# A change to a kernel

A Trainium2 kernel in raw Bass. Each change is traced through the code before it is run; then its result is given, and at the end why.

## The inputs

From the reference program:

~~~python
D_MODEL = 1024
BATCH = 1
SEQ = 256
DEPTH = 1
HEAD_DIM = 64
MIX_WIDTH = D_MODEL
ATT_HEADS = 8
GDN_HEADS = 8
ATT_WIDTH = ATT_HEADS * HEAD_DIM
GDN_WIDTH = GDN_HEADS * HEAD_DIM
MOBA_BLOCK = 256
MOBA_TOPK = 3
MOBA_QCHUNK = 32
GDN_CHUNK = 64
CONV_WIDTH = 4
D_FF = 4 * D_MODEL
REL_BUCKETS = 32
REL_MAX_EXACT = 16
REL_MAX_DIST = 128
EPS = 1e-6
IN_SIZES = [ATT_WIDTH, ATT_WIDTH, ATT_WIDTH, 3 * GDN_WIDTH, GDN_WIDTH, GDN_HEADS, GDN_HEADS]
IN_COLS = sum(IN_SIZES)
CONV_WIDTH_2 = D_MODEL
CONV_K = 3
RET_HEADS = 4
RET_QK_DIM = D_MODEL // RET_HEADS
RET_V_DIM = 2 * RET_QK_DIM
RET_QK = RET_HEADS * RET_QK_DIM
RET_V = RET_HEADS * RET_V_DIM
CHUNK = 128
ROPE_BASE = 10000.0
D_FF_2 = -(-8 * D_MODEL // (3 * 256)) * 256
IN_SIZES_2 = (CONV_WIDTH_2, CONV_WIDTH_2, CONV_WIDTH_2, RET_QK, RET_QK, RET_V, RET_V, D_MODEL, D_MODEL)
N_IN = sum(IN_SIZES_2)
_drawn_inputs = setup_inputs
def setup_inputs(seed=0):
    out = dict(first_inputs(seed))
    for name, value in second_inputs(seed + 1).items():
        if name != "x":
            out[name + "_2"] = value
    return out
def setup_inputs(seed=0):
    import zlib
    import numpy as np
    out = dict(_drawn_inputs(seed))
    spreads = {}
    factors = {'g_ret_2': 6.306, 'g_ffn_2': 3.732}
    for name, (base, spread) in spreads.items():
        noise = np.random.default_rng([zlib.crc32(name.encode()), seed]).standard_normal(out[name].shape)
        drawn = base * np.exp(spread * noise) if base else spread * noise
        out[name] = __import__('jax').numpy.asarray(drawn.astype(out[name].dtype))
    for name, factor in factors.items():
        out[name] = (out[name] * factor).astype(out[name].dtype)
    return out
~~~

## The kernel

This version passes the check below. Parts that the changes do not touch are left out, as marked.

~~~python
import math
from contextlib import ExitStack
import numpy as np
import concourse.bass as bass
from concourse import mybir
F32 = mybir.dt.float32
FR = mybir.dt.float32r
ALU = mybir.AluOpType
ACT = mybir.ActivationFunctionType
AXX = mybir.AxisListType.X
EPS = 1e-6
S = 256
# ... lines 13 to 18 left out
def buckets():
    d = np.arange(256)
    large = 16 + (np.log(np.maximum(d, 1).astype(np.float32) / np.float32(16))
# ... lines 22 to 28 stand in the diff
    i = np.arange(128)[:, None]
    j = np.arange(128)[None, :]
    low = (i // (2 * s) == j // (2 * s)) & (i // s % 2 == 1) & (j // s % 2 == 0)
    return (low | (i == j)).astype(np.float32)
def table_gdn():
    i = np.arange(128)[:, None]
    j = np.arange(128)[None, :]
    same = i // BASE == j // BASE
    parts = [(i <= j).astype(np.float32), -(i < j).astype(np.float32), np.ones((128, 128), np.float32),
# ... lines 38 to 65 left out
    b = np.maximum(m - n, 0).astype(np.float32).reshape(128, 512)
    return np.ascontiguousarray(np.concatenate([a, b], 1))
# ... lines 68 to 74 stand in the diff
    for i in range(2, 16):
        u += [("B", "w_up", 256 * i), ("A", "w_down", 2 * (i - 2))]
    u += [("A", "w_down", 28), ("A", "w_down", 30)]
    u += [("C", "w_in_2", 5120, k) for k in (0, 4)]
    for i in range(4):
        u += [("B", "w_in_2", 256 * i), ("B", "w_in_2", 2048 + 256 * i), ("B", "w_in_2", 1024 + 256 * i)]
    for i in range(4):
        u += [("B", "w_in_2", 3072 + 256 * i), ("B", "w_in_2", 4096 + 256 * i)]
# ... lines 83 to 111 left out
class Line:
    def __init__(self, sem):
        self.sem, self.at, self.strict = sem, {}, False
    def begin(self, e):
        self.e, self.n, self.met, self.arrivals = e, 0, {}, {}
    def tick(self, *names):
        self.n += 1
        for name in names:
            self.at[name] = self.n
        return 1
    def mark(self, name):
        self.at[name] = self.n
    def wait_ge(self, by, name):
        value = by.at[name] if self.strict else by.at.get(name, 1)
        if value and self.met.get(by, 0) < value:
            self.met[by] = value
            self.e.wait_ge(by.sem, value)
    def wait_dma(self, sem, value=16):
        if self.arrivals.get(sem, 0) < value:
            self.arrivals[sem] = value
            self.e.wait_ge(sem, value)
# ... lines 133 to 137 left out
def bc(a, n):
    return a.unsqueeze(2).broadcast_to([128, a.shape[1], n])
def rep(a, m):
    return a.unsqueeze(1).broadcast_to([128, m, a.shape[1]])
def cols(c):
    return slice(c * 512, c * 512 + 512)
def heads(a):
    return a.rearrange("p (h n) -> p h n", n=64)
def halves(a):
    return a.rearrange("p (a s) -> p a s", a=2)
# ... lines 148 to 159 left out
def memory(nc, top):
    M = Memory()
    def sb(stack, name, shape, dt=F32):
        return stack.enter_context(nc.sbuf_tensor("t_" + name, shape, dt))
    M.banks = top.enter_context(nc.psum_tensor("banks", [128, 8, 512], F32))
    M.bank = [M.banks[:, i, :] for i in range(8)]
    M.raw = sb(top, "raw", [128, RR, U])
    M.wh = sb(top, "wh", [128, HR, U], FR)
    M.wl = sb(top, "wl", [128, HR, U], FR)
    M.hx = sb(top, "hx", [128, 8, 2, S], FR)
    M.hh, M.hl = M.hx[:, :, 0, :], M.hx[:, :, 1, :]
    M.x = sb(top, "x", [128, 2, D])
    M.xt = sb(top, "xt", [128, 2, D])
    M.ident = sb(top, "ident", [128, 128])
    M.small = sb(top, "small", [128, 256])
    st = M.st = sb(top, "st", [128, 128])
    M.half = sb(top, "half", [128, 128])
    hold = sb(top, "hold", [128, 2048])
    M.wbc = hold[:, 0:1024]
    M.rest = M.wbc.rearrange("p (i n) -> p i n", i=2)
    M.junk, M.junk2 = hold[:, 1024:1536], hold[:, 1536:2048]
    M.ms, M.mp, M.part, M.xpart = st[:, 0:2], st[:, 2:4], st[:, 4:8], st[:, 8:12]
    M.lg, M.sp = st[:, 16:24], st[:, 24:32]
    M.mv, M.rs = st[:, 40:44].rearrange("p (n w) -> p n w", w=2), st[:, 44:46]
    with ExitStack() as p1:
        cin = M.cin = sb(p1, "cin", [128, 12, S + 3])
        cout = M.cout = sb(p1, "cout", [128, 12, S])
        tm = M.tm = sb(p1, "tm", [128, 2, 1536])
        kb = M.kb = sb(p1, "kb", [128, 2, 512])
        M.dU = sb(p1, "dU", [128, 16, 128])
        M.AT = hold[:].rearrange("p (s n) -> p s n", n=128)
        tab = M.tab = sb(p1, "tab", [128, 10, 128])
        gs = M.gs = sb(p1, "gs", [128, 256])
        M.rbc = sb(p1, "rbc", [128, S])[:]
        cin1 = cin[:].rearrange("p a b -> p (a b)")
        cout1 = cout[:].rearrange("p a s -> p (a s)")
        M.ng8 = kb[:, 0, 0:384]
        M.xT = cout1[:, 0:8 * S]
        M.X = cin1[:, 0:1024].rearrange("p (s n) -> p s n", s=16)
        M.sq = cin1[:, 0:2048]
        M.zz = cin1[:, 2048:3072].rearrange("p (t n) -> p t n", t=2)
        M.nearby = M.xt[:].rearrange("p t (s n) -> p (t s) n", n=128)
        M.XT = M.xt[:, 0, :].rearrange("p (s n) -> p s n", n=64)
        fold = tab[:, 7:10, :].rearrange("p a n -> p (a n)")
        M.levels = [fold[:, 64 * l:64 * l + 64] for l in range(len(LEVELS))]
        M.same64, M.eye64 = fold[:, 192:256], fold[:, 256:320]
# ... lines 206 to 212 stand in the diff
        M.sa1, M.eb1, M.sn = gs[:, 0:16], gs[:, 16:32], gs[:, 32:48]
        M.ea, M.beta, M.graw, M.gcum = gs[:, 48:56], gs[:, 56:72], gs[:, 72:88], gs[:, 88:104]
        M.fold = gs[:, 208:224]
        M.eg, M.kdx, M.rn, M.so = gs[:, 104:120], gs[:, 120:136], gs[:, 136:168], gs[:, 176:192]
        M.ab_ = M.ng8[:, 0:128].rearrange("p (s i) -> p s i", i=BASE)
        M.xc = M.ng8[:, 128:256].rearrange("p (s i) -> p s i", i=BASE)
        M.pr = M.ng8[:, 256:384].rearrange("p (s i) -> p s i", i=BASE)
        M.co = M.sq[:, 1024:2048]
        M.Ug = [heads(kb[:, g, :]) for g in range(2)]
        M.zt = cout1[:, 0:1024].rearrange("p (c n) -> p c n", c=2)
        M.vn, M.S1 = tm[:, 1, 0:512], tm[:, 1, 512:768]
        M.o_all = M.sq[:, 0:1024].rearrange("p (c n) -> p c n", c=2)
        M.qs, M.r1 = M.sq[:, 1024:1536], M.sq[:, 1536:2048]
        M.osq = kb[:].rearrange("p c n -> p (c n)")
        with ExitStack() as pa:
            M.qT = sb(pa, "qT", [128, 4, S])
            M.kTa = sb(pa, "kTa", [128, 4, S])
            M.va = sb(pa, "va", [128, 2, 512])
            M.P = sb(pa, "P", [128, 2, 384])
# ... lines 232 to 240 left out
        M.up = sb(p2, "up", [128, 2, 512])
        M.tail = sb(p2, "tail", [128, 2, 512])
        M.rl = sb(p2, "rl", [128, 2, 512])
        M.sqb = sb(p2, "sqb", [128, 2, 512])
        M.mh = sb(p2, "mh", [128, 6, S], FR)
        M.ml = sb(p2, "ml", [128, 6, S], FR)
    with ExitStack() as p3:
        M.ya = sb(p3, "ya", [128, 2, D])
        M.Dm = sb(p3, "Dm", [128, 4, 512])
        M.vv = sb(p3, "vv", [128, 2, 512])
# ... lines 251 to 261 left out
        M.gt = sb(p3, "gt", [128, 4, S])
        M.rt = sb(p3, "rt", [128, 2, 512])
        M.ry = sb(p3, "ry", [128, 4, S])
        M.rh = sb(p3, "rh", [128, 4, S], FR)
        M.rlo = sb(p3, "rlo", [128, 4, S], FR)
        M.sg = sb(p3, "sg", [128, 2, 2, 512])
        M.gh = sb(p3, "gh", [128, 8, S], FR)
        M.gl_ = sb(p3, "gl_", [128, 8, S], FR)
        M.bn = sb(p3, "bn", [128, 2, 8])
    with ExitStack() as p4:
        M.gl = sb(p4, "gl", [128, 2, 512])
        M.gsum = sb(p4, "gsum", [128, 2, 512])
        M.usum = sb(p4, "usum", [128, 2, 512])
        M.gtail = sb(p4, "gtail", [128, 2, 512])
        M.utail = sb(p4, "utail", [128, 2, 512])
        M.fh = sb(p4, "fh", [128, 4, S], FR)
        M.fl = sb(p4, "fl", [128, 4, S], FR)
    return M
def build(nc, A, out):
    with ExitStack() as top:
        M = memory(nc, top)
        PE, AC, DV, PO = (Line(top.enter_context(nc.semaphore(n + "_done"))) for n in ("pe", "act", "dve", "pool"))
        raw_in = [top.enter_context(nc.semaphore(f"raw_in{i}")) for i in range(RR)]
        LD = {n: top.enter_context(nc.semaphore("in_" + n)) for n in (
            "x0", "x1", "small", "ident", "tab", "onehot", "neg", "rbT", "scr", "skew", "post_mix", "post_mlp",
            "dist", "rope", "g_final", "pre", "wab", *(f"T{h}" for h in range(8)), *(f"xT{p}" for p in range(4)),
            *(f"W{i}_{p}" for i, n in PIECES.items() for p in range(n - 1)))}
        s_out = top.enter_context(nc.semaphore("out_written"))
        at = {}
        H, W = (M.hh, M.hl), (M.wh, M.wl)
        bank, st, gs, tab, ident = M.bank, M.st, M.gs, M.tab, M.ident
# ... lines 293 to 297 left out
        def tensor(e):
# ... lines 299 to 301 left out
            def take(tile, b=None):
                if b is None:
                    b = 4 + turn[0] % 4
                    turn[0] += 1
                at[tile] = b
                return b
# ... lines 308 to 310 left out
            def drain(b, by, name):
                free[b] = (by, name)
            def next_unit():
                i = unit[0]
                unit[0] += 1
                return i
            def all_of(by, name):
                return lambda k: q.wait_ge(by, name)
# ... lines 319 to 326 stand in the diff
                opened(b)
                order = [(c, k, n) for c in range(2) for k in range(8) for n in range(3)]
                for n_, (c, k, n) in enumerate(order):
                    w, a = ((0, 0), (0, 1), (1, 0))[n]
                    m = e.matmul(bank[b][:, c * S:c * S + S], W[w][:, h, k * 256 + c * 128:k * 256 + c * 128 + 128],
                                 H[a][:, k, :], start=k == 0 and n == 0, stop=k == 7 and n == 2)
                    if mid and n_ == 23:
                        mid()
                m.then_inc(q.sem, q.tick(tile, ("unit", i)))
                drain(b, by, name)
            def pieced_unit(tile, by, name, mid=None):
                b, i = take(tile), next_unit()
                assert PLAN[i][0] == "B" and i in PIECES, (i, PLAN[i], tile)
# ... lines 340 to 352 left out
                drain(b, by, name)
            def wide_unit(tile, arrived, by, name, mid=None, pair=None):
# ... lines 355 to 359 left out
                assert PLAN[i][0] == "B" and b % 2 == 0, (i, PLAN[i], tile)
# ... lines 361 to 379 left out
                drain(b, by, name)
                drain(b + 1, by, name)
# ... lines 382 to 432 left out
            def c_block(name, arrived, drains, mid=None, banks=(None, None)):
# ... lines 434 to 440 left out
            def constants(n):
                q.wait_ge(PO, "half")
# ... lines 443 to 473 left out
            def gates_unit():
                b = take("ab", 1)
                opened(b)
                q.wait_ge(PO, "wab")
# ... lines 478 to 485 left out
            def bias_row():
# ... lines 487 to 490 left out
                e.matmul(bank[b][0:8, 0:384], M.rb, M.oh, start=True, stop=True).then_inc(q.sem, q.tick("bias"))
                drain(b, DV, "row")
            def roots():
                b = take("roots", 3)
                opened(b)
                q.wait_dma(LD["ident"])
                for t in range(2):
                    q.wait_ge(PO, ("rstd", "in", t))
                    m = e.matmul(bank[b][:, t * 128:t * 128 + 128], M.ms[:, t:t + 1].broadcast_to([128, 128]), ident[:],
                                 start=True, stop=True)
# ... lines 501 to 507 stand in the diff
                for c in range(2):
                    m = e.matmul(bank[b][:, c * 16:c * 16 + 16], M.ab[:, c * 128:c * 128 + 128], M.fold, start=True,
                                 stop=True)
                m.then_inc(q.sem, q.tick("gates"))
                drain(b, DV, "eb")
            def token_major(w):
                for c in range(2):
                    b = take(("tm", w, c), 2 * w + c if w < 2 else None)
# ... lines 516 to 519 left out
                    m.then_inc(q.sem, q.tick(("tm", w, c)))
                    drain(b, AC, ("sq" if w < 2 else "tm", w, c))
            def queries_and_keys():
                token_major(0)
                token_major(1)
# ... lines 525 to 531 stand in the diff
                elif u == 1:
                    gates()
                    roots()
                elif u == 3:
                    b = take("sums")
                    opened(b)
                    q.wait_dma(LD["tab"])
                    q.wait_ge(DV, "graw")
                    e.matmul(bank[b][:, 0:16], M.triu, M.graw, start=True, stop=True)
                    e.matmul(bank[b][:, 16:32], M.ones, M.graw, start=True, stop=True).then_inc(q.sem, q.tick("sums"))
                    drain(b, DV, "kdx0")
                    for g in range(4):
                        b = take(("decay", g), g)
                        opened(b)
                        for i in range(4):
                            s = 4 * g + i
# ... lines 548 to 556 stand in the diff
                    b = take(("kT", c, w))
                    opened(b)
                    q.wait_ge(DV, name)
                    for a in range(4):
# ... lines 561 to 570 stand in the diff
                    r = slice(64 * w, 64 * w + 64)
                    e.matmul(bank[b][:, 0:128], M.qT[r, p, 0:128], M.kTa[r, p, 0:128], start=True, stop=True)
                for w, b in enumerate(bs):
                    r = slice(64 * w, 64 * w + 64)
                    e.matmul(bank[b][:, 128:384], M.qT[r, p, 128:256], M.kTa[r, p, :], start=True,
                             stop=True).then_inc(q.sem, q.tick(("S", 2 * p + w)))
                    drain(b, DV, ("P", 2 * p + w))
# ... lines 578 to 598 left out
            for g in range(0, 8, 2):
                bs = [take(("KQ", g + w), None if g < 4 else g + w - 4) for w in range(2)]
                q.wait_ge(AC, ("kT", 1, 2))
# ... lines 602 to 643 left out
            for l in range(len(LEVELS)):
                for g in range(2):
# ... lines 646 to 652 left out
                    drain(b, DV, ("Ug", l, g))
# ... lines 654 to 663 left out
                for g in range(2):
                    b = take(("R", l, g))
                    opened(b)
                    q.wait_ge(DV, ("Ug", l, g))
# ... lines 668 to 907 left out
            def added_back(t):
                for c in range(2):
                    drain(2 * t + c, DV, ("add", "ffn", t, c))
# ... lines 911 to 956 left out
        def scalar(e):
# ... lines 958 to 960 left out
            def hi(upto):
                while done[0] < min(upto + 1, len(PLAN)):
# ... lines 963 to 968 left out
                    e.copy(M.wh[:, h, :], M.raw[:, r, :]).then_inc(q.sem, q.tick(("hi", i)))
            def next_unit():
                hi(unit[0] + AHEAD)
                unit[0] += 1
            def hi_piece(p, parts):
                i, n = done[0], U // parts
                done[0] += p == parts - 1
                if p < PIECES.get(i, 1) - 1:
                    q.wait_dma(LD[f"W{i}_{p}"])
# ... lines 978 to 981 left out
                e.copy(M.wh[:, i % HR, p * n:p * n + n], M.raw[:, i % RR, p * n:p * n + n]).then_inc(
                    q.sem, q.tick(("hi", i, p), *[("hi", i)] * (p == parts - 1)))
# ... lines 984 to 986 left out
            def square_of(a, o, name):
                q.wait_ge(q, "junk")
                e.activation(M.junk, a, ACT.Square, scale=1.0 / 32, accum_out=o).then_inc(q.sem, q.tick(name, "junk"))
            q.at["junk"] = 0
            def norm_x(g, t):
                norm_half(g, t, 0)
                norm_half(g, t, 1)
            def norm_half(g, t, c):
                q.wait_ge(DV, ("add", g, t, c))
                square_of(M.x[:, t, cols(c)], M.xpart[:, 2 * t + c:2 * t + c + 1], ("xsq", g, t, c))
            def scale_x(g, t):
                q.wait_ge(PO, ("rstd", g, t))
                e.activation(M.xt[:, t, cols(1)], M.x[:, t, cols(1)], ACT.Copy,
                             scale=M.ms[:, t:t + 1]).then_inc(q.sem, q.tick(("xn", g, t, 1)))
            def leading_of_x(g, t, k, w):
# ... lines 1002 to 1005 left out
                e.activation(M.hh[:, k, t * 128:t * 128 + 128], bank[at["turn", g, t, p]][:, c], ACT.Copy,
                             scale=w[:, k:k + 1]).then_inc(q.sem, q.tick(("xh", g, t, k)))
            def between(g, w, taken, dst):
                def squares(t, c):
                    q.wait_ge(PE, (("mix" if g == "mlp" else "mlp"), t, c))
                    if (t, c) == (1, 1):
                        q.wait_ge(DV, ("m", g, t, c))
                    square_of(bank[2 * t + c][:], M.part[:, 2 * t + c:2 * t + c + 1], ("psq", g, t, c))
# ... lines 1014 to 1026 left out
                for t in range(2):
                    q.wait_ge(PE, ("first", g, t))
                    e.copy(dst[:, t, :], bank[at["first", g, t]][:]).then_inc(q.sem, q.tick(taken(t)))
# ... lines 1030 to 1032 left out
            def leading_of_tokens(*ks):
                for k in ks:
                    q.wait_dma(LD["pre"])
                    q.wait_dma(LD[f"xT{k // 2}"])
                    e.activation(M.hh[:, k, :], M.xT[:, k * S:k * S + S], ACT.Copy,
                                 scale=par("pre_mix")[:, k:k + 1]).then_inc(q.sem, q.tick(("xh", "in", k)))
# ... lines 1039 to 1043 left out
                hi_piece(p, 4)
            q.wait_ge(PE, "ab")
# ... lines 1046 to 1052 stand in the diff
            hi_halves()
            cw = par("conv1").rearrange("p (a k) -> p a k", k=4)
            def silu_of(u):
                q.wait_ge(DV, ("tap", 2 * u + 1, 3))
                o = M.cout[:, 2 * u:2 * u + 2, :]
                e.activation(o, o, ACT.Silu).then_inc(q.sem, q.tick(("silu", u)))
            def token_major(w):
                for c in range(2):
                    b = at["tm", w, c]
                    q.wait_ge(PE, ("tm", w, c))
                    e.copy(M.tm[:, c, w * 512:w * 512 + 512], bank[b][:]).then_inc(q.sem, q.tick(("tm", w, c)))
                    if w < 2:
# ... lines 1065 to 1067 left out
                        e.activation(M.sq[:, o:o + 512], bank[b][:], ACT.Square).then_inc(
                            q.sem, q.tick(("sq", w, c)))
            for u in range(6):
# ... lines 1071 to 1074 left out
                elif u == 0:
                    q.wait_ge(DV, "sn0")
                    e.activation(M.sn, M.sn, ACT.Exp).then_inc(q.sem, q.tick("sn1"))
                    q.wait_ge(DV, "eb")
                    e.activation(M.eb1, M.eb1, ACT.Exp, scale=-1.0).then_inc(q.sem, q.tick("eb1"))
                    q.wait_dma(LD["small"])
# ... lines 1081 to 1102 stand in the diff
                    q.wait_ge(DV, "gc")
# ... lines 1104 to 1116 stand in the diff
            for c in range(2):
# ... lines 1118 to 1131 stand in the diff
                nm, sm = (gs[:, 192 + 4 * (h % 4) + a:194 + 4 * (h % 4) + a] for a in (0, 2))
                q.wait_ge(DV, ("nm", h))
                for i, (lo, hi_) in enumerate(((0, 128), (128, 384))):
                    e.activation(M.Ps[h % 4][:, lo:hi_], M.Ps[h % 4][:, lo:hi_], ACT.Exp, bias=nm[:, i:i + 1],
                                 accum_out=sm[:, i:i + 1]).then_inc(q.sem, q.tick(("exp", h)))
            def att_turn(p):
                for h in (2 * p, 2 * p + 1):
# ... lines 1139 to 1141 left out
                    e.copy(M.PTs[h % 4], bank[at["Pt", h]][:, 0:384]).then_inc(q.sem, q.tick(("PT", h)))
            def att_out(p):
                q.wait_ge(PE, ("PV", p))
                q.wait_ge(PE, "w_in read")
                e.copy(M.hh[:, p, :], bank[3][:, 0:256]).then_inc(q.sem, q.tick(("oh", p)))
            for i in range(2):
                q.wait_ge(PE, ("co", i))
                e.copy(M.co[:, i * 512:i * 512 + 512], bank[i][:]).then_inc(q.sem, q.tick(("co", i)))
# ... lines 1150 to 1152 left out
            for c in range(2):
                q.wait_ge(PE, ("va", c))
                e.activation(M.va[:, c, :], bank[at["va", c]][:], ACT.Copy,
                             scale=M.ms[:, c:c + 1]).then_inc(q.sem, q.tick(("va", c)))
# ... lines 1157 to 1159 left out
            for g in range(2):
                q.wait_ge(PE, ("Xt", g))
                e.copy(M.X[:, 8 * g:8 * g + 8, :], heads(bank[at["Xt", g]][:])).then_inc(q.sem, q.tick(("X", 0, g)))
                att_exp(2 + g)
            att_out(0)
            for l in range(len(LEVELS)):
                if l:
                    for g in range(2):
                        q.wait_ge(PE, ("Xi", l, g))
                        e.copy(M.XT[:, 8 * g:8 * g + 8, :], heads(bank[at["Xi", l, g]][:])).then_inc(
# ... lines 1170 to 1173 left out
                for g in range(2):
                    q.wait_ge(PE, ("R", l, g))
                    e.copy(dst[:, 8 * g:8 * g + 8, :], heads(bank[at["R", l, g]][:])).then_inc(
# ... lines 1177 to 1183 left out
            def first_half(c):
# ... lines 1185 to 1187 left out
                e.copy(M.vn[0:64, :], bank[at["v", c]][0:64, :]).then_inc(q.sem, q.tick(("y1", c)))
            def second_half(c):
                q.wait_ge(PE, ("vm", c))
                e.copy(M.vn[64:128, :], bank[at["v", c]][64:128, :]).then_inc(q.sem, q.tick(("v", c)))
# ... lines 1192 to 1198 left out
            e.copy(M.S1, bank[at["s1"]][:, 0:256]).then_inc(q.sem, q.tick("s1"))
            def gated_norm(c, name):
                q.wait_ge(DV, name)
                e.activation(M.osq[:, c * 512:c * 512 + 512], M.o_all[:, c, :], ACT.Square,
                             scale=0.125).then_inc(q.sem, q.tick(("osq", c)))
            def turn_y(c):
                q.wait_ge(PE, ("ty", c))
                e.copy(M.hh[:, 4:8, c * 128:c * 128 + 128], quarters(bank[at["ty", c]][:])).then_inc(
# ... lines 1207 to 1218 left out
            def tail(i):
# ... lines 1220 to 1223 left out
                e.copy(halves(M.tail[:, q_, :]), both(M.banks, at["f", i], 1)).then_inc(q.sem, q.tick(("tail", i)))
            def leading(i):
# ... lines 1226 to 1229 left out
                e.copy(M.mh[:, 2 * r:2 * r + 2, :].rearrange("p a s -> p (a s)"), M.sqb[:, q_, :]).then_inc(
                    q.sem, q.tick(("mh", i)))
            for i in range(2, 16):
# ... lines 1233 to 1239 left out
                if i == 9:
                    q.wait_ge(DV, "sp0")
                    e.activation(M.sp, M.sp, ACT.Exp).then_inc(q.sem, q.tick("sp1"))
                    q.wait_ge(q, "sp1")
                    e.activation(M.sp, M.sp, ACT.Ln, bias=1.0).then_inc(q.sem, q.tick("sp2"))
# ... lines 1245 to 1251 left out
            def rest(tile, seen):
# ... lines 1253 to 1257 left out
                e.copy(halves(M.rest[:, s, :]), both(M.banks, at[tile], 1)).then_inc(q.sem, q.tick((tile, "rest")))
            for i in range(4):
# ... lines 1260 to 1266 left out
                e.copy(M.yh[:, 2 * i:2 * i + 2, :], M.cv[:, i % 2]).then_inc(q.sem, q.tick(("cyh", i)))
# ... lines 1268 to 1354 left out
            for by in (PE, DV, PO):
                q.wait_ge(by, "ffn")
            for i in range(11):
# ... lines 1358 to 1362 left out
                e.copy(halves(M.gtail[:, q_, :]), both(M.banks, at["fg", i], 1)).then_inc(q.sem, q.tick(("gtail", i)))
# ... lines 1364 to 1367 left out
                e.copy(halves(M.utail[:, q_, :]), both(M.banks, at["fu", i], 1)).then_inc(q.sem, q.tick(("utail", i)))
# ... lines 1369 to 1371 left out
                e.copy(M.fh[:, 2 * q_:2 * q_ + 2, :].rearrange("p a s -> p (a s)"), M.gl[:, q_, :]).then_inc(
# ... lines 1373 to 1377 left out
            for t in range(2):
                norm_x("out", t)
                q.wait_ge(DV, ("xg", t, 0))
                q.wait_ge(PO, ("rstd", "out", t))
                e.activation(M.xt[:, t, 0:384], M.xt[:, t, 0:384], ACT.Copy, scale=M.ms[:, t:t + 1]).then_inc(
                    q.sem, q.tick(("out", t)))
            assert done[0] == len(PLAN)
        def vector(e):
# ... lines 1386 to 1388 left out
            def lo(upto):
                while done[0] < min(upto + 1, len(PLAN)):
# ... lines 1391 to 1395 left out
                    e.tensor_tensor(M.wl[:, h, :], M.raw[:, r, :], M.wh[:, h, :].bitcast(F32),
                                    ALU.subtract).then_inc(q.sem, q.tick(("lo", i)))
            def next_unit():
                lo(unit[0] + AHEAD)
                unit[0] += 1
            def lo_piece(p, parts):
                i, n = done[0], U // parts
                done[0] += p == parts - 1
                if p < PIECES.get(i, 1) - 1:
                    q.wait_dma(LD[f"W{i}_{p}"])
# ... lines 1406 to 1409 left out
                e.tensor_tensor(M.wl[:, i % HR, a], M.raw[:, i % RR, a], M.wh[:, i % HR, a].bitcast(F32),
                                ALU.subtract).then_inc(q.sem, q.tick(("lo", i, p), *[("lo", i)] * (p == parts - 1)))
            def tt(o, a, b, op, *names):
                return e.tensor_tensor(o, a, b, op).then_inc(q.sem, q.tick(*names))
            def ts(o, a, s1, s2, op0, op1, *names):
                if op1 is None:
                    return e.tensor_scalar(o, a, s1, None, op0).then_inc(q.sem, q.tick(*names))
                return e.tensor_scalar(o, a, s1, s2, op0, op1).then_inc(q.sem, q.tick(*names))
            def stt(o, a, s, b, op0, op1, *names):
                return e.scalar_tensor_tensor(out=o, in0=a, scalar=s, in1=b, op0=op0,
                                              op1=op1).then_inc(q.sem, q.tick(*names))
            def norm_x(g, t):
                q.wait_ge(AC, ("xsq", g, t, 1))
                stt(M.ms[:, t:t + 1], M.xpart[:, 2 * t:2 * t + 1], EPS, M.xpart[:, 2 * t + 1:2 * t + 2], ALU.add,
                    ALU.add, ("ms", g, t))
            def scale_x(g, t):
                q.wait_ge(PO, ("rstd", g, t))
# ... lines 1427 to 1447 left out
            def post_half(g, t, c):
                q.wait_ge(PO, ("post", g, t))
# ... lines 1450 to 1473 left out
            def trailing_of_tokens(*ks):
                for k in ks:
                    q.wait_dma(LD["pre"])
                    q.wait_dma(LD[f"xT{k // 2}"])
# ... lines 1478 to 1499 stand in the diff
            lo_piece(0, 2)
            lo_piece(1, 2)
            cw = par("conv1").rearrange("p (a k) -> p a k", k=4)
            rq, rk = (M.rn.rearrange("p (c w h) -> p c w h", c=2, w=2)[:, :, w, :] for w in range(2))
            q.wait_ge(PE, "gates")
            q.wait_dma(LD["small"])
            pv = halves(bank[at["gates"]][:, 0:32])
            for c in range(2):
                q.wait_ge(PO, ("rstd", "in", c))
                stt(M.sa[:, c, :], pv[:, c, 0:8], M.ms[:, c:c + 1], par("dt_bias"), ALU.mult, ALU.add, "sa")
            for c in range(2):
                ts(M.eb[:, c, :], pv[:, c, 8:16], M.ms[:, c:c + 1], None, ALU.mult, None, "eb")
            q.wait_ge(q, "sa")
            stt(M.sn, M.sa1, -1.0, M.sa1, ALU.mult, ALU.min, "sn0")
# ... lines 1514 to 1521 stand in the diff
            q.wait_ge(PE, "bias")
            q.wait_dma(LD["onehot"])
# ... lines 1524 to 1530 stand in the diff
                    q.wait_ge(q, "eb2")
                    e.reciprocal(M.beta, M.eb1).then_inc(q.sem, q.tick("beta"))
                    q.wait_ge(AC, "sn2")
                    stt(M.sn, M.sa1, 0.0, M.sn, ALU.max, ALU.add, "sn3")
                    q.wait_ge(q, "sn3")
# ... lines 1536 to 1550 stand in the diff
                        q.wait_ge(AC if k == 1 else q, ("tap", a, k - 1))
                        stt(M.cout[:, a, :], M.cin[:, a, k:k + S], cw[:, a, k:k + 1], M.cout[:, a, :], ALU.mult,
                            ALU.add, ("tap", a, k))
                if u == 3:
                    q.wait_ge(PE, "sums")
                    b = at["sums"]
# ... lines 1557 to 1569 stand in the diff
                q.wait_ge(AC, ("tm", 1, c))
                tt(heads(M.tm[:, c, 512:1024]), heads(M.tm[:, c, 512:1024]), bc(rk[:, c, :], 64), ALU.mult, ("nk", c))
                q.wait_ge(q, ("nk", c))
                tt(heads(M.kb[:, c, :]), heads(M.tm[:, c, 512:1024]), bc(M.beta[:, 8 * c:8 * c + 8], 64), ALU.mult,
                   ("kb", c))
# ... lines 1575 to 1584 stand in the diff
                P = M.Ps[h % 4]
                q.wait_ge(PE, ("S", h))
# ... lines 1587 to 1593 stand in the diff
                q.wait_ge(q, ("nm0", h))
                ts(nm, nm, -1.0, None, ALU.mult, None, ("nm", h))
            def att_norm(h):
                sm = gs[:, 194 + 4 * (h % 4):196 + 4 * (h % 4)]
# ... lines 1598 to 1600 left out
                for i, (l, r) in enumerate(((0, 128), (128, 384))):
# ... lines 1602 to 1614 left out
            q.wait_ge(q, ("AT", 7))
            tt(M.nearby, M.AT, rep(M.near, 16), ALU.mult, "near")
            q.wait_ge(q, "near")
# ... lines 1618 to 1622 left out
            q.wait_ge(q, "ab_")
# ... lines 1624 to 1634 left out
            e.tensor_copy(M.xc, rep(M.delta, 16)).then_inc(q.sem, q.tick(("xc0", 0)))
# ... lines 1636 to 1673 left out
            for which, dst in enumerate((M.r1, M.qs)):
# ... lines 1675 to 1678 left out
                if which == 0:
                    q.wait_ge(q, ("onto", 0, 1))
                    q.wait_ge(PO, ("vb", 1))
                    tt(M.r1, M.tm[:, 1, 1024:1536], M.r1, ALU.subtract, "r1")
            next_unit()
            def gated_norm(c):
                o, so = M.o_all[:, c, :], M.so[:, c * 8:c * 8 + 8]
                q.wait_ge(AC, ("osq", c))
                e.tensor_reduce(so, heads(M.osq[:, c * 512:c * 512 + 512]), AXX, ALU.add).then_inc(
# ... lines 1688 to 1694 left out
                q.wait_ge(PO, ("so", c))
                tt(heads(o), heads(o), bc(so, 64), ALU.mult, ("on", c))
                q.wait_ge(q, ("on", c))
                q.wait_ge(PO, ("zw", 1))
# ... lines 1699 to 1838 left out
            for h in range(4):
# ... lines 1840 to 1872 left out
                for u in range(2):
                    q.wait_ge(PE, ("rtt", h, u))
                    q.wait_ge(PO, ("gt", h, 3))
# ... lines 1876 to 1928 left out
            for by in (PE, AC, PO):
                q.wait_ge(by, "ffn")
# ... lines 1931 to 1950 left out
            for t in range(2):
                for c in range(2):
# ... lines 1953 to 1956 left out
                    q.wait_ge(q, ("add", "out", t, c))
                    tt(M.xt[:, t, cols(c)], d, M.wbc[:, cols(c)], ALU.mult, ("xg", t, c))
                norm_x("out", t)
                q.wait_ge(PO, ("rstd", "out", t))
# ... lines 1961 to 1963 left out
        def gpsimd(e):
            q = PO
            q.begin(e)
            def tt(o, a, b, op, *names):
                return e.tensor_tensor(o, a, b, op).then_inc(q.sem, q.tick(*names))
# ... lines 1969 to 1971 left out
            def rstd(g, t):
                q.wait_ge(DV, ("ms", g, t))
                root(M.ms[:, t:t + 1], ("rstd", g, t))
            def load_T(h):
                skew, dst = A["skew"], M.Ts[h % 4]
                q.wait_dma(LD["skew"])
                if h >= 4:
                    q.wait_ge(DV, ("P", h - 4))
                e.dma_start(dst[:, 128:384], bass.AP(skew.tensor, h * 128 * 384 + 127,
                                                     [[383, 128], [1, 256]])).then_inc(LD[f"T{h}"], 16)
                e.dma_start(dst[:, 0:128], bass.AP(skew.tensor, h * 128 * 384 + 255,
                                                   [[383, 128], [1, 128]])).then_inc(LD[f"T{h}"], 16)
            e.memset(M.half[:], -0.5).then_inc(q.sem, q.tick("half"))
            e.memset(M.cin[:, :, 0:3], 0.0).then_inc(q.sem, q.tick("pad"))
# ... lines 1986 to 1990 left out
            o = M.wab.rearrange("p (k j) -> p k j", k=8)
            tt(o, o, bc(par("pre_mix"), 32), ALU.mult, "wab")
# ... lines 1993 to 2018 stand in the diff
                o = heads(M.tm[:, c, 1024:1536])
# ... lines 2020 to 2042 stand in the diff
            for c in range(2):
                q.wait_ge(DV, ("so1", c))
# ... lines 2045 to 2054 left out
            for by in (PE, AC, DV):
                q.wait_ge(by, "mix2")
# ... lines 2057 to 2066 left out
            for by in (PE, AC, DV):
                q.wait_ge(by, "conv done")
# ... lines 2069 to 2079 left out
            for by in (PE, AC, DV):
                q.wait_ge(by, "ffn")
# ... lines 2082 to 2084 left out
        def sync(e):
# ... lines 2086 to 2115 left out
            for t in range(2):
                for by, a in ((AC, slice(0, 384)), (DV, slice(384, 1024))):
                    q.wait_ge(by, ("out", t))
# ... lines 2119 to 2173 left out
~~~

## The check

Each version is built for the chip and then run in the instruction-level simulator with its race detector on. The run must end, and the outputs must be finite and agree with the reference within bounds. A version can fail by a data race, a semaphore race, a deadlock, NaN or inf, wrong values, a read of memory that it has not written, or a refusal by the build. The simulator fills memory that was never written with NaN and refuses most reads of bytes that still belong to an earlier tile.

## Change 1, to the kernel above

~~~diff
--- before.py
+++ after.py
@@ -22,7 +22,6 @@
                   / np.float32(math.log(128 / 16)) * np.float32(16)).astype(np.int32)
     return np.where(d < 16, d, np.minimum(large, 31))
 PIECES = {0: 4, 1: 4, 2: 2, 3: 2}
-BY_VECTOR = (0, 5)
 BASE = 8
 LEVELS = (8, 16, 32)
 def level_mask(s):
@@ -68,7 +67,7 @@
 def plan():
     u = [("B", "w_in", 1536 + 256 * i) for i in range(6)]
     u += [("C", "w_in", 3072, k) for k in (0, 4)]
-    u += [("B", "w_in", 256 * i) for i in range(4)]
+    u += [("B", "w_in", 256 * i) for i in (2, 3, 0, 1)]
     u += [("C", "w_in", 1024, k) for k in (0, 4)]
     u += [("A", "w_out", 2 * k) for k in range(4)]
     u += [("C", "w_up", 0, k) for k in (0, 4)]
@@ -206,7 +205,8 @@
         M.kT = cout1[:, 0:1024].rearrange("p (j s) -> p j s", j=4)
         M.kq = cout1[:, 1024:3072].rearrange("p (j c w n) -> p j c w n", j=4, c=2, w=2)
         M.kd = tm[:, 0, 0:512]
-        M.triu, M.nstrict, M.ones, M.near, M.same, delta, M.cap = (tab[:, i, :] for i in range(7))
+        M.triu, M.nstrict, M.ones, M.near, M.same, delta, _ = (tab[:, i, :] for i in range(7))
+        M.ngc = gs[:, 224:240]
         M.delta = delta[:, 0:BASE]
         M.ab = M.dU[:, 0:2, :].rearrange("p a n -> p (a n)")
         M.sa, M.eb = (gs[:, i:i + 16].rearrange("p (c h) -> p c h", c=2) for i in (0, 16))
@@ -319,8 +319,8 @@
             def transpose(o, i):
                 q.wait_dma(LD["ident"])
                 return e.transpose(o, i, ident[:])
-            def b_unit(tile, by, name, mid=None):
-                b, i = take(tile), next_unit()
+            def b_unit(tile, by, name, mid=None, to=None):
+                b, i = take(tile, to), next_unit()
                 assert PLAN[i][0] == "B", (i, PLAN[i], tile)
                 h = i % HR
                 q.wait_ge(DV, ("lo", i))
@@ -501,7 +501,7 @@
                 m.then_inc(q.sem, q.tick("roots"))
                 drain(b, AC, "rbc")
             def gates():
-                b = take("gates", 2)
+                b = take("gates")
                 opened(b)
                 q.wait_ge(AC, "ab")
                 q.wait_ge(DV, "fold")
@@ -525,7 +525,7 @@
             constants(8)
             for u in range(6):
                 at_unit = pieced_unit if u < 4 else b_unit
-                at_unit(("conv", u), *((DV, ("cin", u, 1)) if u in BY_VECTOR else (AC, ("cq", u))),
+                at_unit(("conv", u), DV, ("cin", u),
                         mid=bias_row if u == 2 else queries_and_keys if u == 5 else None)
                 if u == 0:
                     gates_unit()
@@ -548,9 +548,9 @@
                             m = e.matmul(bank[b][:, i * 128:i * 128 + 128],
                                          M.graw[:, s:s + 1].broadcast_to([128, 128]), M.triu, start=True, stop=True)
                         m.then_inc(q.sem, q.tick(("decay", g)))
-                        drain(b, DV, ("dU", g))
+                        drain(b, AC, ("dexp", g))
             c_block("z", x_in, [(AC, ("zz", t)) for t in range(2)], lambda: token_major(2))
-            b_unit(("qk", 0), AC, ("qk", 0))
+            b_unit(("qk", 0), DV, ("qk", 0), to=0)
             for c in range(2):
                 for w, (src, name) in enumerate(((M.tm[:, c, 512:1024], ("nk", c)), (M.kb[:, c, :], ("kb", c)),
                                                  (M.tm[:, c, 0:512], ("nq", c)))):
@@ -561,10 +561,11 @@
                         m = transpose(bank[b][:, a * 128:a * 128 + 128], src[:, a * 128:a * 128 + 128])
                     m.then_inc(q.sem, q.tick(("kT", c, w)))
                     drain(b, AC, ("kT", c, w))
-            b_unit(("qk", 1), AC, ("qk", 1))
+            b_unit(("qk", 1), DV, ("qk", 1), to=1)
             def att_scores(p):
                 bs = [take(("S", 2 * p + w)) for w in range(2)]
-                q.wait_ge(PO, ("qs", 2 + p // 2))
+                q.wait_ge(DV, ("qk", 1))
+                q.wait_ge(AC, ("qk", 3))
                 for b in bs:
                     opened(b)
                 for w, b in enumerate(bs):
@@ -1046,7 +1047,9 @@
             e.copy(M.ab, bank[at["ab"]][:, 0:S]).then_inc(q.sem, q.tick("ab"))
             for t in range(2):
                 q.wait_dma(LD[f"x{t}"])
-                square_of(M.x[:, t, cols(1)], M.xpart[:, 2 * t + 1:2 * t + 2], ("xsq", "in", t, 1))
+                q.wait_ge(q, "junk")
+                e.activation(M.AT[:, 8:16, :].rearrange("p s n -> p (s n)"), M.x[:, t, :], ACT.Square, scale=1.0 / 32,
+                             accum_out=M.xpart[:, t:t + 1]).then_inc(q.sem, q.tick(("xsq", t), "junk"))
             hi_halves()
             q.wait_ge(PE, "roots")
             e.copy(M.rbc, bank[at["roots"]][:, 0:S]).then_inc(q.sem, q.tick("rbc"))
@@ -1081,22 +1084,10 @@
                     e.activation(M.ea, par("A_log"), ACT.Exp).then_inc(q.sem, q.tick("ea"))
                     q.wait_ge(q, "sn1")
                     e.activation(M.sn, M.sn, ACT.Ln, bias=1.0).then_inc(q.sem, q.tick("sn2"))
-                if u in BY_VECTOR:
-                    by = DV
-                else:
-                    by = PO
-                    q.wait_ge(PE, ("conv", u))
-                    e.copy(M.cin[:, 2 * u:2 * u + 2, 3:], halves(bank[at["conv", u]][:])).then_inc(
-                        q.sem, q.tick(("cq", u)))
-                if u > 2:
-                    if u == 3:
-                        silu_of(0)
-                        silu_of(1)
-                    silu_of(u - 1)
+                q.wait_ge(DV, ("cin", u))
                 q.wait_ge(PO, "pad")
                 for i in range(2):
                     a = 2 * u + i
-                    q.wait_ge(by, ("cin", u, i))
                     e.activation(M.cout[:, a, :], M.cin[:, a, 0:S], ACT.Copy,
                                  scale=cw[:, a, 0:1]).then_inc(q.sem, q.tick(("tap", a, 0)))
                 if u == 3:
@@ -1104,13 +1095,27 @@
                     e.activation(M.eg, M.gcum, ACT.Exp).then_inc(q.sem, q.tick("eg"))
                     q.wait_ge(DV, "kdx0")
                     e.activation(M.kdx, M.kdx, ACT.Exp).then_inc(q.sem, q.tick("kdx"))
+                    q.wait_ge(DV, "ngc")
+                    for g in range(4):
+                        b = at["decay", g]
+                        q.wait_ge(PE, ("decay", g))
+                        for i in range(4):
+                            s = 4 * g + i
+                            e.activation(M.dU[:, s, :], bank[b][:, i * 128:i * 128 + 128], ACT.Exp,
+                                         bias=M.ngc[:, s:s + 1]).then_inc(q.sem, q.tick(("dexp", g)))
+                    silu_of(0)
+                    silu_of(1)
+                elif u == 4:
+                    silu_of(2)
+                    silu_of(3)
                 elif u == 5:
+                    silu_of(4)
                     silu_of(5)
             def qk(u):
                 next_unit()
                 q.wait_ge(PE, ("qk", u))
-                e.activation((M.qT, M.kTa)[u // 2][:, 2 * (u % 2):2 * (u % 2) + 2, :], halves(bank[at["qk", u]][:]),
-                             ACT.Copy, scale=(0.125, 1.0)[u // 2]).then_inc(q.sem, q.tick(("qk", u)))
+                e.activation(M.qT[:, 2 * (u % 2):2 * (u % 2) + 2, :], halves(bank[at["qk", u]][:]), ACT.Copy,
+                             scale=0.125).then_inc(q.sem, q.tick(("qk", u)))
             next_unit()
             token_major(2)
             next_unit()
@@ -1118,14 +1123,12 @@
                 q.wait_ge(PE, ("z", c))
                 q.wait_ge(PO, ("rstd", "in", c))
                 e.activation(M.zz[:, c, :], bank[at["z", c]][:], ACT.Silu, scale=M.ms[:, c:c + 1]).then_inc(q.sem, q.tick(("zz", c)))
-            q.wait_ge(DV, ("dU", 3))
-            e.activation(M.dU[:], M.dU[:], ACT.Exp).then_inc(q.sem, q.tick("dexp"))
-            qk(0)
+            next_unit()
             for c in range(2):
                 for w, dst in enumerate((M.kT[:, :, c * 128:c * 128 + 128], M.kq[:, :, c, 0, :], M.kq[:, :, c, 1, :])):
                     q.wait_ge(PE, ("kT", c, w))
                     e.copy(dst, quarters(bank[at["kT", c, w]][:])).then_inc(q.sem, q.tick(("kT", c, w)))
-            qk(1)
+            next_unit()
             qk(2)
             qk(3)
             def att_exp(h):
@@ -1478,22 +1481,14 @@
                     q.wait_ge(AC, ("xh", "in", k))
                     stt(M.hl[:, k, :], M.xT[:, k * S:k * S + S], par("pre_mix")[:, k:k + 1],
                         M.hh[:, k, :].bitcast(F32), ALU.mult, ALU.subtract, ("xl", "in", k))
-            def squares(t):
-                q.wait_dma(LD[f"x{t}"])
-                if t:
-                    q.wait_ge(q, ("xsq", "in", 0, 0))
-                e.scalar_tensor_tensor(out=M.junk2, in0=M.x[:, t, cols(0)], scalar=1.0 / 1024, in1=M.x[:, t, cols(0)],
-                                       op0=ALU.mult, op1=ALU.mult, accum_out=M.xpart[:, 2 * t:2 * t + 1]).then_inc(
-                                           q.sem, q.tick(("xsq", "in", t, 0)))
-                q.wait_ge(q, ("xsq", "in", t, 0))
-                norm_x("in", t)
             for p in range(4):
                 trailing_of_tokens(2 * p, 2 * p + 1)
                 lo_piece(p, 4)
             for p in range(4):
                 lo_piece(p, 4)
-            squares(0)
-            squares(1)
+            for t in range(2):
+                q.wait_ge(AC, ("xsq", t))
+                ts(M.ms[:, t:t + 1], M.xpart[:, t:t + 1], EPS, None, ALU.add, None, ("ms", "in", t))
             q.wait_dma(LD["ident"])
             e.tensor_reduce(M.fold, ident[:].rearrange("p (g j) -> p j g", g=4)[:, 16:32, :], AXX, ALU.add).then_inc(
                 q.sem, q.tick("fold"))
@@ -1514,8 +1509,7 @@
             def scaled(u):
                 q.wait_ge(PE, ("conv", u))
                 q.wait_ge(AC, "rbc")
-                tt(M.cin[:, 2 * u:2 * u + 2, 3:], halves(bank[at["conv", u]][:]), rep(M.rbc, 2), ALU.mult,
-                   ("cin", u, 0), ("cin", u, 1))
+                tt(M.cin[:, 2 * u:2 * u + 2, 3:], halves(bank[at["conv", u]][:]), rep(M.rbc, 2), ALU.mult, ("cin", u))
             scaled(0)
             lo_piece(0, 2)
             lo_piece(1, 2)
@@ -1524,7 +1518,10 @@
             q.wait_dma(LD["neg"])
             tt(M.rrow, bank[at["bias"]][0:8, 0:384], M.ng, ALU.add, "row")
             for u in range(6):
-                next_unit()
+                if u:
+                    scaled(u)
+                if u < 5:
+                    next_unit()
                 if u == 0:
                     q.wait_ge(AC, "eb1")
                     ts(M.eb1, M.eb1, 1.0, None, ALU.add, None, "eb2")
@@ -1536,15 +1533,6 @@
                     q.wait_ge(AC, "ea")
                     stt(M.graw.rearrange("p (c h) -> p c h", c=2), M.sn.rearrange("p (c h) -> p c h", c=2), -1.0,
                         rep(M.ea, 2), ALU.mult, ALU.mult, "graw")
-                elif u == 5:
-                    scaled(5)
-                    for c in range(2):
-                        for w in range(2):
-                            q.wait_ge(AC, ("sq", w, c))
-                    e.tensor_reduce(M.rn, heads(M.sq), AXX, ALU.add).then_inc(q.sem, q.tick("rn0"))
-                    q.wait_ge(q, "rn0")
-                    ts(rq, rq, EPS, 64.0, ALU.add, ALU.mult, "rn1")
-                    ts(rk, rk, EPS, None, ALU.add, None, "rn1")
                 for k in range(1, 4):
                     for i in range(2):
                         a = 2 * u + i
@@ -1557,13 +1545,20 @@
                     e.tensor_copy(M.gcum, bank[b][:, 0:16]).then_inc(q.sem, q.tick("gc"))
                     q.wait_ge(q, "gc")
                     tt(M.kdx, bank[b][:, 16:32], M.gcum, ALU.subtract, "kdx0")
+                    ts(M.ngc, M.gcum, -1.0, None, ALU.mult, None, "ngc")
+                elif u == 4:
                     for g in range(4):
-                        b = at["decay", g]
-                        q.wait_ge(PE, ("decay", g))
-                        for i in range(4):
-                            s = 4 * g + i
-                            stt(M.dU[:, s, :], bank[b][:, i * 128:i * 128 + 128], M.gcum[:, s:s + 1], M.cap,
-                                ALU.subtract, ALU.min, ("dU", g))
+                        q.wait_ge(AC, ("dexp", g))
+                    tt(M.dU[:], M.dU[:], rep(M.triu, 16), ALU.min, "dU")
+                elif u == 5:
+                    next_unit()
+                    for c in range(2):
+                        for w in range(2):
+                            q.wait_ge(AC, ("sq", w, c))
+                    e.tensor_reduce(M.rn, heads(M.sq), AXX, ALU.add).then_inc(q.sem, q.tick("rn0"))
+                    q.wait_ge(q, "rn0")
+                    ts(rq, rq, EPS, 64.0, ALU.add, ALU.mult, "rn1")
+                    ts(rk, rk, EPS, None, ALU.add, None, "rn1")
             next_unit()
             q.wait_ge(PO, "rn")
             for c in range(2):
@@ -1575,10 +1570,15 @@
             next_unit()
             for c in range(2):
                 tt(heads(M.tm[:, c, 0:512]), heads(M.tm[:, c, 0:512]), bc(rq[:, c, :], 64), ALU.mult, ("nq", c))
-            q.wait_ge(AC, "dexp")
+            def keys(u):
+                q.wait_ge(PE, ("qk", u))
+                tt(M.kTa[:, 2 * u:2 * u + 2, :], halves(bank[at["qk", u]][:]), rep(M.rbc, 2), ALU.mult, ("qk", u))
+            keys(0)
+            q.wait_ge(q, "dU")
             tt(M.AT, M.dU[:], rep(M.nstrict, 16), ALU.mult, "dS")
             next_unit()
             next_unit()
+            keys(1)
             def att_scores(h):
                 nm = gs[:, 192 + 4 * (h % 4):194 + 4 * (h % 4)]
                 parts = ((0, 128), (128, 384))
@@ -1587,7 +1587,9 @@
                 if h >= 4:
                     q.wait_ge(PE, ("Pt", h - 4))
                 q.wait_dma(LD[f"T{h}"], 32)
-                tt(P, bank[at["S", h]][:, 0:384], M.Ts[h % 4], ALU.add, ("P", h))
+                for i, (l, r) in enumerate(parts):
+                    stt(P[:, l:r], bank[at["S", h]][:, l:r], M.ms[:, i:i + 1], M.Ts[h % 4][:, l:r], ALU.mult, ALU.add,
+                        ("P", h))
                 q.wait_ge(q, ("P", h))
                 for i, (l, r) in enumerate(parts):
                     e.tensor_reduce(nm[:, i:i + 1], P[:, l:r], AXX, ALU.max).then_inc(q.sem, q.tick(("nm0", h)))
@@ -1993,26 +1995,12 @@
             rstd("in", 0)
             rstd("in", 1)
             e.dma_start(tab[:], A["tab"].rearrange("p (a n) -> p a n", n=128)).then_inc(LD["tab"], 16)
-            def scaled_sums(u):
-                for i in range(2):
-                    o = M.cin[:, 2 * u + i, 3:]
-                    q.wait_ge(AC, ("cq", u))
-                    q.wait_ge(AC, "rbc")
-                    tt(o, o, M.rbc, ALU.mult, ("cin", u, i))
-            scaled_sums(1)
             q.wait_ge(DV, "row")
             e.dma_start(A["scr"], M.rrow).then_inc(LD["scr"], 16)
-            scaled_sums(2)
             q.wait_dma(LD["scr"])
             e.dma_start(A["skew"], bass.AP(A["scr"].tensor, 0, [[384, 8], [0, 128], [1, 384]])).then_inc(LD["skew"], 16)
-            scaled_sums(3)
-            scaled_sums(4)
             load_T(0)
             load_T(1)
-            def scaled(u):
-                o = (M.qT, M.kTa)[u // 2][:, 2 * (u % 2):2 * (u % 2) + 2, :]
-                q.wait_ge(AC, ("qk", u))
-                tt(o, o, rep(M.rbc, 2), ALU.mult, ("qs", u))
             q.wait_ge(DV, "rn1")
             root(M.rn, "rn")
             for c in range(2):
@@ -2020,23 +2008,18 @@
                 q.wait_ge(AC, ("tm", 2, c))
                 q.wait_ge(DV, "beta")
                 tt(o, o, bc(M.beta[:, 8 * c:8 * c + 8], 64), ALU.mult, ("vb", c))
+            q.wait_ge(AC, ("kT", 1, 2))
+            q.wait_ge(AC, "kdx")
+            tt(heads(M.kd), heads(M.tm[:, 0, 512:1024]), bc(M.kdx[:, 0:8], 64), ALU.mult, "kd")
+            q.wait_ge(DV, "ab_")
+            for h in range(2, 8):
+                load_T(h)
+            q.wait_ge(DV, ("Ug", 2, 1))
             for c in range(2):
                 z = heads(M.zz[:, c, :])
                 q.wait_ge(AC, ("zz", c))
                 q.wait_dma(LD["small"])
                 tt(z, z, rep(par("gdn_w"), 8), ALU.mult, ("zw", c))
-            scaled(0)
-            q.wait_ge(AC, ("kT", 1, 2))
-            q.wait_ge(AC, "kdx")
-            tt(heads(M.kd), heads(M.tm[:, 0, 512:1024]), bc(M.kdx[:, 0:8], 64), ALU.mult, "kd")
-            scaled(1)
-            scaled(2)
-            q.wait_ge(DV, "ab_")
-            load_T(2)
-            load_T(3)
-            scaled(3)
-            for h in range(4, 8):
-                load_T(h)
             for by in (PE, AC, DV):
                 q.wait_ge(by, "attention")
             e.dma_start(M.wbc, A["post_mix"].partition_broadcast(128)).then_inc(LD["post_mix"], 16)
~~~

### Trace

1. Hunks in order.
- `BY_VECTOR` goes.
- `plan()` permutes the four `w_in` B units to columns 512, 768, 0, 256.
- `M.cap` becomes `_`; `M.ngc = gs[:, 224:240]` is new.
- `b_unit` gains `to`; `gates` leaves bank 2 for the rotation over banks 4 to 7.
- The conv drains become `(DV, ("cin", u))`, the decay drains `(AC, ("dexp", g))`.
- `qk` 0 and 1 go to banks 0 and 1, drained by DV. `att_scores` waits on DV `("qk", 1)` and AC `("qk", 3)`.
- ACT: whole-row squares into `M.AT[:, 8:16]`, no conv copies, sixteen biased exps, a new silu order, `qk` 0 and 1 reduced to `next_unit()`.
- DV: `squares` goes; `scaled(u)` runs for every u; `ngc`, a min with `triu`, `keys(0/1)` and a score add scaled by `ms`.
- Pool: `scaled_sums` and `scaled` go, the `load_T` calls move, `zw` waits for `("Ug", 2, 1)`.

2. Permuted plan. Units 8 and 9 now load columns 512 and 768, the keys; units 10 and 11 load the queries. `keys(u)` writes `M.kTa[:, 2u:2u+2, :]` for u = 0, 1. ACT `qk(2)`, `qk(3)` write `M.qT[:, 0:2]`, `M.qT[:, 2:4]` with scale 0.125. Each head pair lands in its slot, and the unit totals stay equal: ACT trades `qk(0)` and `qk(1)` for two `next_unit()` calls, while DV moves its u = 5 call behind `scaled(5)`.

3. Is the query norm still applied? The keys get `rbc` along tokens. The query side has `M.ms[:, i:i + 1]` in the score add: columns 0:128 hold queries 0..127 (i = 0), columns 128:384 hold queries 128..255 (i = 1), matching the two matmuls. Bias `T` is added after the scaling. The operands are one PSUM tensor, one SBUF tensor and one SBUF pointer, within the PSUM page's limit of one PSUM tensor input. The value is the same up to rounding. Both writes tick `("P", h)`, and the bank's drain uses the later tick.

4. Input squares. The row of 1024 goes to hold columns 1024:2048, formerly `junk` and `junk2`. Scale 1/32 squared is 1/1024, so `xpart[:, t]` is the mean. t = 0 skips the wait (`at["junk"] = 0`); t = 1 waits for t = 0's tick. DV waits for `("xsq", t)` before `ms`, and Pool's `rstd` waits for `ms`. `AT` gets its next printed write from `dS`, long after.

5. Conv loop by hand. DV `scaled(0)` waits for `rbc`, which comes from `roots`, which needs `rstd`, `ms` and the squares; ACT issues `ab` and the squares first, so no cycle appears. At u = 1, `scaled(1)` waits for conv 1. At u = 3, conv 3 needs `lo` 3, and `next_unit()` at u = 0, 1, 2 has reached 2 + AHEAD. At u = 5, conv 5 needs `lo` 5, covered by 4 + AHEAD. AHEAD of 1 suffices. ACT waits for `("cin", u)` before tap 0, and DV taps wait for ACT tap 0, so DV's own write to `cin` is ordered by semaphores. The pad columns are covered by ACT's wait on `pad`.

6. Does conv 5's mid stall? `queries_and_keys` needs silu of units 0 to 3. These are issued at u = 3 and u = 4, whereas ACT's wait on `("cin", 5)` comes at u = 5. `silu_of(3)` waits for tap (7, 3), issued by DV at u = 3. This closes. ACT's squares into `sq` cover `cin1` up to 2048 (rows 0 to 7), and those taps finished before silu 3. `zz` follows silu 5, hence tap (11, 3).

7. Rotation. conv 0 = 4, conv 1 = 5, gates = 6, conv 2 = 7; bias may take one more in left-out lines. Each later rotating tile waits for one four takes back. conv 3 waits for cin 0 or cin 1, and DV issues both before needing conv 3. The decay tiles in banks 0, 1 and 3 wait for earlier tiles; `tm` then waits for `dexp`, issued by ACT at u = 3. `qk` 0 on bank 0 waits for `("sq", 0, 0)`, `qk` 1 on bank 1 for `("sq", 0, 1)`. The later rotation shifts by one; `wide_unit` asserts `b % 2 == 0`, but how it picks b is left out.

8. Decay. PSUM holds G[j] on column j; the bias `-G[i]` gives exp(G[j] − G[i]). `ngc` is ticked before ACT's wait, after DV waited for `gc`. `M.ab` aliases dU rows 0 and 1; ACT waits for `("decay", g)`, a later PE tick than the gates matmuls, and matmuls complete in order. DV waits for all four `dexp`, then takes min with `triu`: for i <= j the value is at most 1 apart from rounding and survives; for i > j it becomes 0. The arrival of `tab` reaches DV through PE's wait and `dexp`. `dS` waits for `dU`.

9. Overflow question. For i > j the exponent is positive and may pass 88, giving inf. min(inf, 0) is 0, and the `nstrict` multiply sees only finite values, so no NaN follows. Whether the drawn decays reach inf cannot be computed from the printed inputs. The stated check requires finite outputs, which hold.

10. `keys(0)` waits for unit 8. DV has issued eight `next_unit` calls, enough for `lo` 8 with AHEAD of 1. The `kT` transposes need `nk`, `kb` and `nq`, all issued before `keys(0)`. `att_scores` waits for `("qk", 3)`; were pair 0's scores issued before unit `qk` 3 on PE, this would hang. Lines 578 to 598 are left out. ACT's printed stream drains `qk(3)` before the `co` copies, with no exp printed ahead of it.

11. Pool. `load_T(0)` and `load_T(1)` now follow the skew DMA directly. Their start depends on `row`, hence on PE's bias and everything before it; the place of `Ts` is left out. `load_T(4)` to `load_T(7)` wait for P 0..3. The wait for `("Ug", 2, 1)` exists, since LEVELS has three entries. The later Pool products `so` and `zw` that DV is seen to want come in the gated norm, after the levels. `kd` still waits for `("kT", 1, 2)`. In gs, columns 224:240 clear fold (208:224) and the statistics (192:208).

12. Weighing. No printed line yields a fault. The riskiest new access is the exp written over `dU`, closed by `q.wait_ge(AC, ("dexp", g))` and the min with `triu`. Residual doubt sits in an intermediate inf, the order of `qk` 3 against the first scores, and the shifted rotation. The forecast is a pass.

Verdict before the run: it passes the check (chance of passing: 73 in 100).

### Result

The version produced NaN or inf.

~~~text
NonfiniteError: dt.float32@banks_set+384:[[4096, 128], [1, 128]]_acted has 506 nonfinite elements, 3.08837890625%
~~~

## Trying a fix

Step 9 foresaw this fault but allowed the inf: `banks_set+384` is bank 0, i = 3, g = 0, so s = 3; its biased `ACT.Exp` gives 506 nonfinite values of 16384. A repair must bound the exponent before `Exp`; all sixteen slices need it, and ACT can supply it.

~~~diff
--- before.py
+++ after.py
@@ -207,5 +207,4 @@
         M.kd = tm[:, 0, 0:512]
         M.triu, M.nstrict, M.ones, M.near, M.same, delta, _ = (tab[:, i, :] for i in range(7))
-        M.ngc = gs[:, 224:240]
         M.delta = delta[:, 0:BASE]
         M.ab = M.dU[:, 0:2, :].rearrange("p a n -> p (a n)")
@@ -1096,5 +1095,4 @@
                     q.wait_ge(DV, "kdx0")
                     e.activation(M.kdx, M.kdx, ACT.Exp).then_inc(q.sem, q.tick("kdx"))
-                    q.wait_ge(DV, "ngc")
                     for g in range(4):
                         b = at["decay", g]
@@ -1102,6 +1100,9 @@
                         for i in range(4):
                             s = 4 * g + i
-                            e.activation(M.dU[:, s, :], bank[b][:, i * 128:i * 128 + 128], ACT.Exp,
-                                         bias=M.ngc[:, s:s + 1]).then_inc(q.sem, q.tick(("dexp", g)))
+                            e.activation(M.dU[:, s, :], bank[b][:, i * 128:i * 128 + 128], ACT.Relu, scale=-1.0,
+                                         bias=M.gcum[:, s:s + 1]).then_inc(q.sem, q.tick(("drop", g)))
+                        q.wait_ge(q, ("drop", g))
+                        e.activation(M.dU[:, 4 * g:4 * g + 4, :], M.dU[:, 4 * g:4 * g + 4, :], ACT.Exp,
+                                     scale=-1.0).then_inc(q.sem, q.tick(("dexp", g)))
                     silu_of(0)
                     silu_of(1)
@@ -1546,5 +1547,4 @@
                     q.wait_ge(q, "gc")
                     tt(M.kdx, bank[b][:, 16:32], M.gcum, ALU.subtract, "kdx0")
-                    ts(M.ngc, M.gcum, -1.0, None, ALU.mult, None, "ngc")
                 elif u == 4:
                     for g in range(4):
~~~

`Relu` of G[i] − G[j] is never negative, so `Exp` with scale -1.0 stays within 0 and 1. For i <= j the decay is unchanged; for i > j the result is 1, which the min with `triu` turns into 0. ACT already waits for `gc`, and a wait on `drop` orders the exp in place. The new risk is small; a fault hidden so far in the left-out score order, the rotation or the earlier `load_T` calls weighs more. Chance of passing: 71 in 100.

The patched version passed the check.

The run confirms that the bounded exponent meets the check; the patched version was not run on a chip. The patch cures the overflow itself: `Relu` bounds the argument and the min with `triu` still masks it. It gives up the one-pass exponential: ACT now runs a second activation per group, behind a wait on `drop`. The subtract and min on DV before the exp, as in the kernel before the change, would be another place.

## Why change 1 failed

The deciding rule comes from the message: an activation result is checked as it is made, so the later `ALU.min` with `triu` runs too late. In the kernel before the change, `M.cap` with `ALU.min` bounded the argument before the exp.

By the code's arithmetic a chip would likely lose nothing (not run): if the overflowing exp writes +inf or a large finite value, the min with 0 makes it 0.

The trace in hindsight. Step 9 went wrong. It asked the right question, saw that "the exponent is positive and may pass 88, giving inf", and closed it with "The stated check requires finite outputs, which hold". Only the kernel's outputs were considered, although the check also lists "NaN or inf" as a failure of its own. It was assumed that an intermediate value goes unexamined.

The printed diff pointed at the danger: the old code applied its min before `ACT.Exp`, and the change moved the min behind it. The drawn decays were not printed as numbers, so the overflow could not be proved. Yet a sum of up to 127 decay steps without a bound, in sixteen slots, made it the leading risk, where step 12 ranked it as residual doubt beside queue order. Step 12 also called the exp over `dU` closed by the semaphore wait and the min with `triu`; neither bounds the value that the exp itself writes, so "No printed line yields a fault" was false.

Step 8's algebra of the final values holds, but it judged only what survives the min. The two other doubts in step 12, unit `qk` 3 and the rotation, concern lines that the patch leaves alone, and the patched version passed.

To carry over. When a change moves a clamp or mask from before an exponential to after it, bound the exponential's argument over the entries later discarded too, because this simulator rejects a nonfinite activation result even if a later min would erase it.
